# A change to a kernel

A Trainium2 kernel in raw Bass. Each change is traced through the code before it is run; then its result is given, and at the end why.

## The inputs

From the reference program:

~~~python
D_MODEL = 1024
BATCH = 1
SEQ = 512
DEPTH = 2
DEC_BATCH = 1
DEC_SEQ = 64
PAST_LEN = 128
CHUNK = 64
N_PAR_LAYERS = (DEPTH + 1) // 2
N_GM_LAYERS = DEPTH // 2
POOL_WINDOWS = (2, 4, 8, 16)
POOL_GROUPS = 4
POOL_GROUP_DIM = D_MODEL // 8
POOL_WIDTH = POOL_GROUPS * POOL_GROUP_DIM
POOL_STATE = max(POOL_WINDOWS) - 1
N_HEADS = 8
HEAD_DIM = D_MODEL // 16
N_KV_HEADS = 4
Q_PER_KV = N_HEADS // N_KV_HEADS
ATT_WIDTH = N_HEADS * HEAD_DIM
N_IDX_HEADS = 8
IDX_DIM = 64
TOPK_MAX = 256
Q_BLOCK = 128
ROPE_THETA = 500000.0
MIX_WIDTH = POOL_WIDTH + ATT_WIDTH
GM_CHUNK = 128
GM_HALF = D_MODEL
GM_GROUPS = 8
GM_GROUP_DIM = GM_HALF // GM_GROUPS
N_EXPERT_GROUPS = 4
EXPERTS_PER_GROUP = 8
N_EXPERTS = N_EXPERT_GROUPS * EXPERTS_PER_GROUP
TOPK_IN_GROUP = 2
D_EXPERT = D_MODEL // 4
MOE_BLOCK = 128
RMS_EPS = 1e-6
LN_EPS = 1e-5
kernel_name = "hybrid_pool_dsa_gmlp_hmoe_stream_step"
~~~

The reference program's inputs, by name, type and shape:

~~~text
x_prompt: float32 [1, 512, 1024]
x_sample: float32 [1, 64, 1024]
cache_k: float32 [1, 1, 128, 4, 64]
cache_v: float32 [1, 1, 128, 4, 64]
cache_idx_k: float32 [1, 1, 128, 64]
state_pool: float32 [1, 1, 15, 512]
norm_mix: float32 [2, 1024]
norm_ffn: float32 [2, 1024]
norm_final: float32 [1024]
par_w_in: float32 [1, 1024, 2120]
par_pool_w: float32 [1, 4, 128, 128]
par_pool_scale: float32 [1, 512]
par_w_out: float32 [1, 1024, 1024]
gm_w_in: float32 [1, 1024, 2048]
gm_ln_g: float32 [1, 1024]
gm_ln_b: float32 [1, 1024]
gm_ws: float32 [1, 8, 128, 128]
gm_bs: float32 [1, 8, 128]
gm_w_out: float32 [1, 1024, 1024]
moe_router_group: float32 [2, 1024, 4]
moe_router_expert: float32 [2, 1024, 32]
moe_w_gate: float32 [2, 32, 1024, 256]
moe_w_up: float32 [2, 32, 1024, 256]
moe_w_down: float32 [2, 32, 256, 1024]
~~~

## The kernel

This version passes the check below. Parts that the changes do not touch are left out, as marked.

~~~python
from contextlib import ExitStack
import numpy as np
import concourse.bass as bass
from concourse import mybir
F32 = mybir.dt.float32
BF16 = mybir.dt.bfloat16
I32 = mybir.dt.int32
U32 = mybir.dt.uint32
ALU = mybir.AluOpType
ACT = mybir.ActivationFunctionType
AX = mybir.AxisListType
P = 128
D = 1024
C = D // P
TP, TS = 512, 64
T = TP + TS
PAST = 128
ROWS = [P] * (TP // P) + [TS]
T0 = [P * j for j in range(len(ROWS))]
NT = len(ROWS)
PW_ = 512
# ... lines 22 to 28 left out
NE, EG, NGRP = 32, 8, 4
FE = 256
BLK = 64
PAIRS = NE * BLK // P
MAIN = NE * BLK
NOV = 18
NPB = PAIRS + NOV // 2
OOB = 1 << 15
# ... lines 37 to 44 left out
CON = {}
# ... lines 46 to 52 left out
def constants():
    con = np.zeros((P, NCON), np.float32)
    def put(name, a):
        lo, hi = CON[name]
# ... lines 57 to 80 left out
def build(nc, a, out):
    es = ExitStack()
    with es:
        sb = lambda name, shape, dt=F32: es.enter_context(nc.sbuf_tensor(name, shape, dt))
        sem = lambda name: es.enter_context(nc.semaphore(name))
        ps = [es.enter_context(nc.psum_tensor(f"bank{i}", [P, 512], F32)) for i in range(8)]
        dram = lambda name, shape, dt=F32: nc.dram_tensor(name, shape, dt, kind="Internal").ap()
        h_rows = [dram(f"h_rows{l}", [T, D]) for l in range(2)]
        y_rows = [dram(f"y_rows{l}", [2 * T, D]) for l in range(2)]
        x = sb("x", [P, NT, D])
        hT = sb("hT", [P, C, T])
        ring = sb("ring", [P, 24576])
        mid = sb("mid", [P, 7168])
        dw = sb("dw", [P, 2, C, 512])
# ... lines 95 to 103 left out
        tab = sb("tab", [P, NPB, 2], I32)
        m8 = sb("m8", [P, 8])
        gates = sb("gates", [P, NT, 2])
        gix = sb("gix", [P, 2, 2], I32)
        six = sb("six", [P, 2, 2], I32)
        ovf = sb("ovf", [P, NOV + 2], I32)
        def c_(name, n=None):
            lo, hi = CON[name]
# ... lines 112 to 119 left out
        qiT = cut(ring, 4 * T).rearrange("p (a t) -> p a t", a=4)
        kiT = cut(ring, TP)
        kiTs = cut(ring, PAST + TS)
        rl = cut(ring, 1024).rearrange("p (a n) -> p a n", a=2)
        pool_out = rl.rearrange("p a n -> p (a n)").rearrange("p (a n) -> p a n", a=2)
        sm = cut(ring, 1024).rearrange("p (a n) -> p a n", a=2)
        pr = cut(ring, 1024).rearrange("p (a n) -> p a n", a=2)
        pT = cut(ring, 1024).rearrange("p (a n) -> p a n", a=2)
        kdc = pT.rearrange("p a n -> p (a n)")[:, 0:640].rearrange("p (a n) -> p a n", a=5)
        kd = cut(ring, 1024).rearrange("p (b a n) -> p b a n", b=2, a=4)
        at[0] = 8192
        R = cut(ring, NT * QKV).rearrange("p (j n) -> p j n", j=NT)
        qT = cut(ring, 4 * T).rearrange("p (a t) -> p a t", a=4)
        kT = cut(ring, NKV * TP).rearrange("p (a t) -> p a t", a=NKV)
        kTs = cut(ring, NKV * (PAST + TS)).rearrange("p (a t) -> p a t", a=NKV)
        index = cut(ring, NT * TP).rearrange("p (j n) -> p j n", j=NT)
        vc = cut(ring, 256)
        kic = cut(ring, 64)
# ... lines 138 to 143 stand in the diff
        lng, lnb = ring[:, 21504:22528], ring[:, 22528:23552]
        wsm = ring[:, 23552:24576].rearrange("p (g n) -> p g n", g=8)
        hr = mid[:, 0:2048].rearrange("p (b n) -> p b n", b=2)
        junk = mid[:, 6144:7168]
        ckr = mid[:, 2048:2304]
        dT = mid[:, 0:4 * T].rearrange("p (g t) -> p g t", g=NG)
        line = mid[:, 2304:2304 + NG * LINE].rearrange("p (g t) -> p g t", g=NG)
        ta, tb = mid[:, 4728:4728 + LINE], mid[:, 4728 + LINE:4728 + 2 * LINE]
        rt = mid[:, 6144:6528].rearrange("p (a n) -> p a n", a=4)
        pw = mid[:, 6528:7040].rearrange("p (g n) -> p g n", g=NG)
        sp15 = sb("sp15", [HIST, 512])
        xg = hr
        xT = mid[:, 2048:4096].rearrange("p (b c n) -> p b c n", b=2, c=C)
# ... lines 157 to 163 stand in the diff
        def rcut(n, k=None):
            w = rq[:, rat[0]:rat[0] + n]
            rat[0] += n
# ... lines 167 to 172 left out
        lem = rcut(NT * NE, NT)
# ... lines 174 to 176 left out
        oh = [rcut(NT * NE, NT) for _ in range(2)]
        mbf = rcut(NT * NE // 2).bitcast(BF16).rearrange("p (j n) -> p j n", j=NT)
        cnt = rcut(NE)
        cnti = rcut(NE).bitcast(I32)
# ... lines 181 to 199 left out
        s_dw, s_dwf = [sem(f"dense_loaded{b}") for b in range(2)], sem("dense_used")
# ... lines 201 to 205 left out
        s_res = sem("residual_added")
# ... lines 207 to 220 left out
        s_tab, s_tabc = sem("slots_inverted"), sem("slot_tab_written")
        s_kvo, s_poo, s_gvo, s_out = sem("kv_out"), sem("pool_state_out"), sem("gm_v_out"), sem("y_out")
        s_wst, s_wsm, s_gps, s_gev = sem("ws_turned"), sem("ws_masked"), sem("gm_in_done"), sem("gelu_done")
# ... lines 224 to 230 stand in the diff
        s_xt, s_xte, s_gud = sem("x_turned"), sem("xT_copied"), sem("gate_up_done")
# ... lines 232 to 241 stand in the diff
        tasks = [("turn", 0)]
        tasks += [("proj", q, j) for q in (0, 1) for j in range(NT)]
        tasks += [("proj", 2, 0)] + [("turn", 1 + j) for j in range(NT)]
# ... lines 245 to 255 left out
        def _(sp):
            def dense(q):
                if q >= 2:
                    sp.wait_ge(s_dwf, q - 1)
                if q < 4:
                    lo = PW_ + order(q)
                    src = a["par_w_in"][0, :, lo:lo + QC].rearrange("(p c) n -> p c n", c=C)
                elif q == 4:
                    src = a["par_w_in"][0, :, 0:PW_].rearrange("(p c) n -> p c n", c=C)
                elif q < 7:
                    src = a["par_w_out"][0, :, (q - 5) * 512:(q - 4) * 512].rearrange("(c p) n -> p c n", c=C)
                elif q < 11:
                    lo = [1024, 1536, 0, 512][q - 7]
                    src = a["gm_w_in"][0, :, lo:lo + 512].rearrange("(p c) n -> p c n", c=C)
                else:
                    src = a["gm_w_out"][0, :, (q - 11) * 512:(q - 10) * 512].rearrange("(p c) n -> p c n", c=C)
                sp.dma_start(dw[:, q % 2, :, 0:src.shape[2]], src).then_inc(s_dw[q % 2], 16)
# ... lines 273 to 276 left out
                sp.dma_start(gain[:, :], src.partition_broadcast(P)).then_inc(s_gain, 16)
            def load_router(l):
                if l:
# ... lines 280 to 332 stand in the diff
            for j in range(1, 4):
                sp.dma_start(x[:, j, :], a["x_prompt"][0, P * j:P * j + P, :]).then_inc(s_xl[j], 16)
            sp.dma_start(x[0:TS, 4, :], a["x_sample"][0]).then_inc(s_xl[4], 16)
# ... lines 336 to 339 left out
            dense(0)
            dense(1)
# ... lines 342 to 347 left out
            for q in range(2, 7):
                dense(q)
            sp.wait_ge(s_rope, 2 * NT)
            for o, lo, w in ((2, OK_, 256), (3, OV, 256), (4, OKI, 64)):
                dst = out[o][0, 0] if o == 4 else out[o][0, 0].rearrange("t h d -> t (h d)")
                sp.dma_start(dst.rearrange("(j p) n -> p j n", p=P), R[:, 0:4, lo:lo + w]).then_inc(s_kvo, 16)
                dst = out[o + 4][0, 0] if o == 4 else out[o + 4][0, 0].rearrange("t h d -> t (h d)")
                sp.dma_start(dst, R[0:TS, 4, lo:lo + w]).then_inc(s_kvo, 16)
            sp.wait_ge(s_poe, 1)
            for k in range(2):
                sp.dma_start(out[5 + 4 * k][0, 0], pool_out[0:HIST, k, :]).then_inc(s_poo, 16)
            sp.wait_ge(s_kvo, 16 * 6)
# ... lines 360 to 369 stand in the diff
            combine(0)
            for b in range(2):
                sp.dma_start(*((lng, a["gm_ln_g"][0].partition_broadcast(P)) if b else
# ... lines 373 to 381 stand in the diff
            sp.wait_ge(s_ln, NT)
            sp.dma_start(out[10][0, 0], v[0:TS, 4, :]).then_inc(s_gvo, 16)
            dense(11)
# ... lines 385 to 391 stand in the diff
            combine(1)
            for j in range(NT):
                sp.wait_ge(s_h, 4 * NT + j + 1)
                dst = out[0][0, T0[j]:T0[j] + P, :] if j < 4 else out[1][0]
                sp.dma_start(dst, hr[0:ROWS[j], j % 2, :]).then_inc(s_hst[j % 2], 16)
# ... lines 397 to 400 left out
        def _(pool):
            done = [0]
            def link(ins):
                done[0] += 1
                ins.then_inc(s_pc, 1)
                pool.wait_ge(s_pc, done[0])
# ... lines 407 to 415 left out
            for g in range(NG):
                src, w = line[:, g, :], 1
                for i in range(g + 1):
                    dst = (ta, tb)[i % 2]
# ... lines 420 to 422 left out
                dst = (ta, tb)[(g + 1) % 2]
# ... lines 424 to 428 left out
            def carry(signal, to, before):
                pool.wait_ge(signal, before)
                pool.tensor_tensor(cell[:, to:to + 1], cell[:, 4:5], cell[:, 5:6], ALU.add).then_inc(signal, 1)
            def take_index(dst, l, i, n):
                pool.tensor_copy(dst, tab[:, bass.ds(i, 1), :].rearrange("p a v -> p (a v)")).then_inc(s_cry[l], 1)
                carry(s_cry[l], 2 * l, 2 * n + 1)
            def gather(l, i, b, n, turned=None):
                if turned is not None:
                    pool.wait_ge(s_xt, turned + PAIRS * l)
# ... lines 438 to 440 left out
            def scatter(l, i, b, n):
                pool.wait_ge(s_yea, i + 1 + PAIRS * l)
                pool.wait_ge(s_yed, i + 1 + PAIRS * l)
                take_index(six[:, b, :], l, i, n)
                pool.indirect_dma_start(y_rows[l], bass.IndirectOffsetOnAxis(ap=six[:, b, 1:2], axis=0), yb[:, b, :], None,
                                        bounds_check=2 * T - 1, oob_is_err=False).then_inc(s_sc[l][b], 16)
            for l in range(2):
                pool.wait_ge(s_tabc, l + 1)
# ... lines 449 to 455 left out
                    scatter(l, i, b, 2 * i + 3)
                with pool.Fori(0, PAIRS // 2 - 1) as r:
                    step(2 * r, 0)
# ... lines 459 to 476 stand in the diff
                        pool.wait_ge(o_sc[l], 16 * m + 16)
# ... lines 478 to 483 stand in the diff
            def copy(dst, src):
                return act.activation(dst, src, ACT.Copy)
            def norm(n):
                def square(j):
                    if n == 0:
                        act.wait_ge(s_xl[j], 16)
                    else:
                        act.wait_ge(s_res, [0, 10, 15, 25, 30][n] - NT + j + 1)
                    act.activation(junk[0:ROWS[j], :], x[0:ROWS[j], j, :], ACT.Square, scale=D ** -0.5,
                                   accum_out=st[0:ROWS[j], j:j + 1]).then_inc(s_ssq, 1)
                    act.wait_ge(s_ssq, NT * n + j + 1)
                    act.activation(st[0:ROWS[j], 5 + j:6 + j], st[0:ROWS[j], j:j + 1], ACT.Sqrt, bias=eps[0:ROWS[j], 0:1]).then_inc(s_rs, 1)
                def hT_copy(j):
                    act.wait_ge(s_tp, NT * n + j + 1)
                    for k in range(2):
                        ins = copy(hT[:, 4 * k:4 * k + 4, T0[j]:T0[j] + ROWS[j]],
                                   ps[2 * (j % 2) + k][:, :].rearrange("p (c t) -> p c t", c=4)[:, :, 0:ROWS[j]])
                    ins.then_inc(s_ht, 1)
                square(0)
                for j in range(NT):
                    if j + 1 < NT:
                        square(j + 1)
                    if n < 4:
                        hT_copy(j)
            act.wait_ge(s_eps, 2)
            norm(0)
            for task in tasks:
# ... lines 511 to 525 left out
                elif task[0] == "turn":
# ... lines 527 to 534 left out
                    elif i < 6:
                        j = i - 1
                        copy(qiT[:, :, T0[j]:T0[j] + ROWS[j]], b0[:, :, 0:ROWS[j]])
                        dst = kiT[:, T0[j]:T0[j] + P] if j < 4 else kiTs[:, PAST:PAST + TS]
                        copy(dst, b1[:, 0, 0:ROWS[j]]).then_inc(s_te, 1)
                    else:
                        j = i - 6
                        copy(qT[:, :, T0[j]:T0[j] + ROWS[j]], b0[:, :, 0:ROWS[j]])
                        dst = kT[:, :, T0[j]:T0[j] + P] if j < 4 else kTs[:, :, PAST:PAST + TS]
                        copy(dst, b1[:, :, 0:ROWS[j]]).then_inc(s_te, 1)
# ... lines 545 to 560 left out
            def probsT(u):
# ... lines 562 to 565 left out
                src, dst = (z.rearrange("p (c n) -> p c n", c=4) for z in (ps[u % 2][:, :], pT[:, u % 2, :]))
                if b < 4:
                    copy(dst[:, 0:b + 1, :], src[:, 0:b + 1, :]).then_inc(s_pte, 1)
                else:
                    copy(dst[:, 0, 0:TS], src[:, 0, 0:TS])
                    copy(dst[0:TS, 1, 0:TS], src[0:TS, 1, 0:TS]).then_inc(s_pte, 1)
            def heads(k):
                b, g = k // NKV, k % NKV
                act.wait_ge(s_pv, 2 * k + 2)
                copy(hT[:, 4 + g, T0[b]:T0[b] + ROWS[b]], ps[4 + k % 2][:, 0:ROWS[b]]).then_inc(s_oe, 1)
# ... lines 576 to 593 left out
            def experts(l):
# ... lines 595 to 597 left out
                def turned(i, b, first=False):
                    act.wait_ge(s_xt, i + 1 + PAIRS * l)
                    if not first:
                        act.wait_ge(s_gud, i - 1 + PAIRS * l)
# ... lines 602 to 604 left out
                def rest(i, b, g, first=False, last=False):
                    act.wait_ge(s_gud, i + 1 + PAIRS * l)
                    if not (first and b == 0):
                        act.wait_ge(s_hh, i + PAIRS * l)
                    act.activation(sg, ps[2 + b][:, 0:FE], ACT.Silu).then_inc(s_sg, 1)
                    if not (last and b == 1):
                        turned(i + 1, 1 - b, first and b == 0)
                    act.wait_ge(s_dd, i + 1 + PAIRS * l)
                    if not first:
                        act.wait_ge(s_sc[l][b], 16 * g)
# ... lines 615 to 625 left out
                with act.If(npairs > 0):
                    with act.Fori(0, npairs) as m:
                        act.wait_ge(o_t[l], m + 1)
                        for k in range(2):
                            ins = copy(xT[:, 0, 4 * k:4 * k + 4, :], ps[k][:, :].rearrange("p (c t) -> p c t", c=4))
                        ins.then_inc(o_te[l], 1)
                        act.wait_ge(o_gu[l], m + 1)
                        act.activation(sg, ps[2][:, 0:FE], ACT.Silu).then_inc(o_sg[l], 1)
# ... lines 634 to 671 left out
            norm(3)
            experts(1)
            norm(4)
        @block.vector
        def _(dve):
            done = [0]
            def link(ins):
                done[0] += 1
                ins.then_inc(s_dc, 1)
                dve.wait_ge(s_dc, done[0])
            def inverse_root(r, square, root, e, dst):
                link(dve.reciprocal(dst, root))
                link(dve.scalar_tensor_tensor(st[0:r, 60:61], square, e, dst, ALU.add, ALU.mult))
# ... lines 685 to 694 stand in the diff
                        if n < 4:
                            dve.wait_ge(s_tp, NT * n + j - 1)
                        if n in (1, 3, 4):
                            before = {1: 0, 3: 1, 4: 2}[n] * (3 - j % 2) + j // 2
                            dve.wait_ge(s_hst[j % 2], 16 * before)
                    dve.scalar_tensor_tensor(hr[0:r, j % 2, :], x[0:r, j, :], st[0:r, 14 + j:15 + j], gain[0:r, :],
                                             ALU.mult, ALU.mult).then_inc(s_h, 1)
            def rope(j, lo, nh, dup, dst_n):
                r = ROWS[j]
                hv = R[0:r, j, lo:lo + nh * HD].rearrange("p (h d) -> p h d", h=nh)
# ... lines 705 to 708 left out
                dve.tensor_tensor(t[0], x1, co, ALU.mult)
                dve.tensor_tensor(t[1], x2, si, ALU.mult)
                dve.tensor_tensor(t[2], x2, co, ALU.mult)
# ... lines 712 to 731 left out
            def index_add(b):
                r, n = ROWS[b], nkeys(b)
                acc = index[0:r, b, 0:n]
                for h in range(NIH):
# ... lines 736 to 738 left out
                    if h == 0:
                        dve.tensor_scalar(acc, rl[0:r, u % 2, 0:n], wi, None, ALU.mult).then_inc(s_ia, 1)
                    else:
                        dve.scalar_tensor_tensor(acc, rl[0:r, u % 2, 0:n], wi, acc, ALU.mult, ALU.add).then_inc(s_ia, 1)
                    dve.wait_ge(s_ia, u + 1)
            def top_k(b):
# ... lines 745 to 751 left out
                dve.tensor_scalar(acc, acc, 0.5 * (NEG_SEL + NEG_ADM), NEG, ALU.is_gt, ALU.mult).then_inc(s_mb, 1)
# ... lines 753 to 763 left out
            def masked(u):
# ... lines 765 to 773 left out
                dve.tensor_tensor_reduce(sm[0:r, u % 2, 0:n], ps[2 + u % 2][0:r, 0:n], index[0:r, b, 0:n], 1.0, -3.0e38,
                                         ALU.add, ALU.max, st[0:r, 20 + u % 2:21 + u % 2]).then_inc(s_sm, 1)
                dve.wait_ge(s_sm, u + 1)
                dve.tensor_scalar(st[0:r, 10 + u % 2:11 + u % 2], st[0:r, 20 + u % 2:21 + u % 2], -SCALE, None,
                                  ALU.mult).then_inc(s_nm, 1)
            def normed(u):
# ... lines 780 to 783 left out
                dve.tensor_scalar(pr[0:r, u % 2, 0:n], pr[0:r, u % 2, 0:n], st[0:r, 22 + u % 2:23 + u % 2], None,
                                  ALU.mult).then_inc(s_pr, 1)
# ... lines 786 to 790 left out
            def dense_out(k):
                for n in range(2 * NT):
# ... lines 793 to 796 left out
                    dve.tensor_tensor(xs, xs, ps[4 + n % 4][0:r, :], ALU.add).then_inc(s_res, 1)
            def route(l):
# ... lines 799 to 817 left out
                dve.tensor_tensor(mbf, oh[0], oh[1], ALU.add).then_inc(s_m, 1)
# ... lines 819 to 827 left out
                link(dve.scalar_tensor_tensor(slt, pp, float(BLK), dlt.unsqueeze(1).to_broadcast([P, NT, NE]), ALU.is_ge, ALU.mult))
                link(dve.tensor_tensor(slt, slt, pp, ALU.add))
                link(dve.tensor_tensor(slt, slt, bc("base"), ALU.add))
                for k in range(2):
                    link(dve.tensor_tensor(slo, slt, oh[k], ALU.mult))
                    link(dve.tensor_reduce(slf[:, :, k:k + 1], slo, AX.X, ALU.add))
# ... lines 834 to 840 left out
                link(dve.tensor_tensor(ohh, c_("iota")[:, 0:NPB].unsqueeze(1).to_broadcast([P, 2 * NT, NPB]),
                                       slh[:, 0].unsqueeze(2).to_broadcast([P, 2 * NT, NPB]), ALU.is_equal))
                parts = c_("parts", 2).rearrange("p h (a v) -> p h a v", v=2)
                for h in range(2):
# ... lines 845 to 850 stand in the diff
                link(dve.tensor_copy(ov2[:, NOV:NOV + 1], inc[:, NE - 1:NE]))
# ... lines 852 to 860 stand in the diff
                link(dve.tensor_tensor(gdf[:, :, 0:1], gdf[:, :, 0:1], gdf[:, :, 1:2], ALU.mult))
                link(dve.reciprocal(gates[:, :, 0:1], gdf[:, :, 0:1]))
                link(dve.tensor_tensor(gates[:, :, 1:2], gates[:, :, 0:1], gsm[:, :, 1:2], ALU.mult))
            def experts(l):
                def pair(i, b, g, first=False):
                    dve.wait_ge(s_sg, i + 1 + PAIRS * l)
                    if not (first and b == 0):
                        dve.wait_ge(s_ht2, i + PAIRS * l)
                    dve.tensor_tensor(hh, sg, ps[2 + b][:, FE:2 * FE], ALU.mult).then_inc(s_hh, 1)
                    dve.wait_ge(s_ht2, i + 1 + PAIRS * l)
                    if not first:
                        dve.wait_ge(s_dd, i - 1 + PAIRS * l)
                    dve.tensor_copy(hhT[:, b], ps[4][:, 0:256].rearrange("p (c n) -> p c n", c=2)).then_inc(s_hte, 1)
                    dve.wait_ge(s_dd, i + 1 + PAIRS * l)
                    if not first:
                        dve.wait_ge(s_sc[l][b], 16 * g)
                    dve.tensor_copy(yb[:, b, 0:512], ps[6][:, :]).then_inc(s_yed, 1)
                pair(0, 0, 0, True)
                pair(1, 1, 0, True)
                with dve.Fori(1, PAIRS // 2) as r:
                    pair(2 * r, 0, r)
                    pair(2 * r + 1, 1, r)
                dve.wait_ge(s_ovf, l + 1)
                npairs = dve.value_load(ovf[0:1, NOV + 1:NOV + 2], min_val=0, max_val=NOV // 2)
                with dve.If(npairs > 0):
                    with dve.Fori(0, npairs) as m:
                        dve.wait_ge(o_sg[l], m + 1)
                        dve.tensor_tensor(hh, sg, ps[2][:, FE:2 * FE], ALU.mult).then_inc(o_h[l], 1)
                        dve.wait_ge(o_ht[l], m + 1)
                        dve.tensor_copy(hhT[:, 0], ps[4][:, 0:256].rearrange("p (c n) -> p c n", c=2)).then_inc(o_hte[l], 1)
                        dve.wait_ge(o_d[l], m + 2)
# ... lines 892 to 904 stand in the diff
            dense_out(0)
            zero_logits(0)
# ... lines 907 to 913 stand in the diff
                                        c_("tri").unsqueeze(1).to_broadcast([P, 4, P]), ALU.mult)
            ins.then_inc(s_wsm, 1)
            dve.wait_ge(s_gml, 48)
            for j in range(NT):
# ... lines 918 to 924 left out
                dve.scalar_tensor_tensor(v[0:r, j, :], v[0:r, j, :], st[0:r, 36 + 2 * j:37 + 2 * j], lng[0:r, :], ALU.subtract, ALU.mult).then_inc(s_vc, 1)
# ... lines 926 to 928 left out
                dve.scalar_tensor_tensor(v[0:r, j, :], v[0:r, j, :], st[0:r, 51 + j:52 + j], lnb[0:r, :], ALU.mult, ALU.add).then_inc(s_ln, 1)
            def mix_out(j):
# ... lines 931 to 936 left out
                for k in range(2):
                    ins = dve.tensor_tensor(v[0:r, j, k * 512:k * 512 + 512].rearrange("p (g n) -> p g n", g=4),
                                            ps[2 * (j % 2) + k][0:r, :].rearrange("p (g n) -> p g n", g=4),
                                            gbias[0:r, 4 * k:4 * k + 4].unsqueeze(2).to_broadcast([r, 4, P]), ALU.add)
                ins.then_inc(s_mxe, 1)
                dve.wait_ge(s_mxe, j + 1)
            def gate(n):
# ... lines 944 to 947 left out
                dve.tensor_tensor(vs, vs, ut[0:r, n % 2, :], ALU.mult).then_inc(s_gu, 1)
# ... lines 949 to 952 left out
                gate(3 * NT + j)
            dense_out(1)
            zero_logits(1)
# ... lines 956 to 962 stand in the diff
                return pe.transpose(dst, src, ident[0:k, 0:k])
            def norm_turn(n, j):
                r = ROWS[j]
# ... lines 966 to 968 left out
                for c in range(C):
                    ins = turn(ps[2 * (j % 2) + c // 4][:, (c % 4) * P:(c % 4) * P + r], hr[0:r, j % 2, c:D:C], r)
# ... lines 971 to 976 left out
            for task in tasks:
                if task[0] == "proj":
# ... lines 979 to 989 left out
                    if j == NT - 1:
                        pe.wait_ge(s_pps, n + 1)
                        pe.nop().then_inc(s_dwf, 1)
                elif task[0] == "pool":
# ... lines 994 to 1002 left out
                    if m == 7:
                        pe.wait_ge(s_pps, n + 1)
                        pe.nop().then_inc(s_dwf, 1)
# ... lines 1006 to 1031 left out
                else:
# ... lines 1033 to 1038 left out
                    lo = 64 * (h % 2)
                    keys = kiTs if b == 4 else kiT
                    pe.matmul(ps[2 + u % 2][0:ROWS[b], 0:nkeys(b)], qiT[lo:lo + 64, h // 2, T0[b]:T0[b] + ROWS[b]],
                              keys[lo:lo + 64, 0:nkeys(b)], start=True, stop=True).then_inc(s_is, 1)
            def scores(u):
# ... lines 1044 to 1049 left out
                lo, g = 64 * (h % 2), h // 2
                keys = kTs if b == 4 else kT
                pe.matmul(ps[2 + u % 2][0:ROWS[b], 0:nkeys(b)], qT[lo:lo + 64, g, T0[b]:T0[b] + ROWS[b]],
                          keys[lo:lo + 64, g, 0:nkeys(b)], start=True, stop=True).then_inc(s_s, 1)
# ... lines 1054 to 1066 left out
            def values(u):
                b, h = u // NH, u % NH
                r, k2, lo = ROWS[b], u // 2, 64 * (h % 2)
# ... lines 1070 to 1100 left out
            def dense_out(k, ready):
                for n in range(2 * NT):
# ... lines 1103 to 1107 left out
                    if n >= 4:
                        pe.wait_ge(s_res, 15 * k + n - 3)
# ... lines 1110 to 1113 left out
                    if j == NT - 1:
                        pe.wait_ge(s_ops, 10 * k + n + 1)
                        pe.nop().then_inc(s_dwf, 1)
            def route(l):
# ... lines 1118 to 1133 left out
                for j in range(NT):
                    for i in range(j + 1):
                        k, r = ROWS[i], ROWS[j]
                        w = cbf[0:k, 0, 0:r] if i == j else cbf[0:k, 1, 0:r]
                        pe.matmul(ps[5][0:r, NE * j:NE * j + NE], w, mbf[0:k, i, :], start=(i == 0), stop=(i == j))
# ... lines 1139 to 1143 left out
                for i in range(2 * NT):
                    for h in range(2):
                        r = ROWS[i // 2]
                        ins = pe.matmul(ps[5][:, 192:192 + 2 * NPB], ohl[0:r, i, :], sval[0:r, h, i].rearrange("p q v -> p (q v)"),
                                        start=(i == 0 and h == 0), stop=(i == 2 * NT - 1 and h == 1))
                ins.then_inc(s_tab, 1)
            def experts(l):
                def turn_rows(b):
# ... lines 1152 to 1162 stand in the diff
                        ins = turn(ps[4][:, c * P:(c + 1) * P], hh[:, c:FE:2], P)
                    return ins
                def down(b):
                    for c in range(2):
                        for hf in range(2):
                            for k in range(2):
                                ins = pe.matmul(ps[6 + hf][64 * k:64 * k + 64, :], hhT[:, b, c, 64 * k:64 * k + 64],
                                                wdn[b][:, k, c, hf * 512:hf * 512 + 512], start=(c == 0), stop=(c == 1))
                    return ins
                def turned(i, b, g, first=False):
                    pe.wait_ge(s_xg[l][b], 16 * g)
# ... lines 1174 to 1185 stand in the diff
                    if not (first and b == 0):
                        pe.wait_ge(s_hte, i + PAIRS * l)
                    turn_hidden().then_inc(s_ht2, 1)
                    pe.wait_ge(s_wd[l][b], 32 * g)
                    pe.wait_ge(s_hte, i + 1 + PAIRS * l)
                    if not (first and b == 0):
                        pe.wait_ge(s_yea, i + PAIRS * l)
# ... lines 1193 to 1207 stand in the diff
                    with pe.Fori(0, npairs) as m:
# ... lines 1209 to 1219 stand in the diff
            def mixer_ready(n, j):
                if n < NT:
                    pe.wait_ge(s_oe, NKV * (j + 1))
# ... lines 1223 to 1235 left out
            def gm_in(n):
# ... lines 1237 to 1246 left out
                if j == NT - 1:
                    pe.wait_ge(s_gps, n + 1)
                    pe.nop().then_inc(s_dwf, 1)
# ... lines 1250 to 1301 left out
~~~

## The check

Each version is built for the chip and then run in the instruction-level simulator with its race detector on. The run must end, and the outputs must be finite and agree with the reference within bounds. A version can fail by a data race, a semaphore race, a deadlock, NaN or inf, wrong values, a read of memory that it has not written, or a refusal by the build. The simulator fills memory that was never written with NaN and refuses most reads of bytes that still belong to an earlier tile.

## Change 1, to the kernel above

~~~diff
--- before.py
+++ after.py
@@ -138,6 +138,7 @@
         kdi = cut(ring, 256).rearrange("p (b n) -> p b n", b=2)
         assert at[0] <= 24576
         wgu = [ring[:, 12288 * b:12288 * b + 8192].rearrange("p (e c n) -> p e c n", e=2, c=C) for b in range(2)]
+        wgu.append(dw)
         wdn = [ring[:, 12288 * b + 8192:12288 * b + 12288].rearrange("p (e c n) -> p e c n", e=2, c=2) for b in range(2)]
         ut = ring[:, 20480:21504].rearrange("p (b n) -> p b n", b=2)
         wsr = ring[:, 20480:21504].rearrange("p (g n) -> p g n", g=8)
@@ -157,7 +158,7 @@
         yb = mid[:, 4096:6144].rearrange("p (b n) -> p b n", b=2)
         sg, hh = mid[:, 6144:6400], mid[:, 6400:6656]
         hhT = mid[:, 6656:7168].rearrange("p (b c n) -> p b c n", b=2, c=2)
-        cb = mid[:, 0:4096].rearrange("p (b k n) -> p b k n", b=2, k=2)
+        cb = ring[:, 10240:20480].rearrange("p (j k n) -> p j k n", j=NT, k=2)
         v = mid[:, 2048:7168].rearrange("p (j n) -> p j n", j=NT)
         rq = hT[:, :, :].rearrange("p c t -> p (c t)")
         rat = [0]
@@ -224,7 +225,7 @@
         s_ln, s_mx, s_mxe, s_gu, s_gt, s_gte = (sem("v_normed"), sem("mixed"), sem("mixed_copied"), sem("gated"),
                                                sem("gated_turned"), sem("gated_copied"))
         L2 = range(2)
-        s_wgu = [[sem(f"gate_up_loaded{l}{b}") for b in range(2)] for l in L2]
+        s_wgu = [[sem(f"gate_up_loaded{l}{b}") for b in range(3)] for l in L2]
         s_wd = [[sem(f"down_loaded{l}{b}") for b in range(2)] for l in L2]
         s_xg = [[sem(f"gathered{l}{b}") for b in range(2)] for l in L2]
         s_sc = [[sem(f"scattered{l}{b}") for b in range(2)] for l in L2]
@@ -232,10 +233,10 @@
         s_sg, s_hh, s_ht2 = sem("silu_done"), sem("hidden"), sem("hidden_turned")
         s_hte, s_dd, s_yea, s_yed = sem("hiddenT"), sem("down_done"), sem("y_by_act"), sem("y_by_dve")
         s_moe = [sem(f"moe_done{l}") for l in L2]
-        s_cl = [[sem(f"y_loaded{l}{b}") for b in range(2)] for l in L2]
+        s_cl = [sem(f"y_loaded{j}") for j in range(NT)]
         s_cry, o_cry = ([sem(f"{n}{l}") for l in L2] for n in ("carried", "ov_carried"))
-        o_w, o_xg, o_t, o_te, o_gu = ([sem(f"ov_{n}{l}") for l in L2] for n in
-                                      ("weights", "gathered", "turned", "xT", "gate_up"))
+        o_wgu, o_wd, o_xg, o_t, o_te, o_gu = ([sem(f"ov_{n}{l}") for l in L2] for n in
+                                              ("gate_up_loaded", "down_loaded", "gathered", "turned", "xT", "gate_up"))
         o_sg, o_h, o_ht, o_hte, o_d, o_y, o_sc = ([sem(f"ov_{n}{l}") for l in L2] for n in
                                                   ("silu", "hidden", "hid_turned", "hiddenT", "down", "y", "scattered"))
         IDX_TILES = [1, 2, 3, 4]
@@ -280,53 +281,61 @@
                     sp.wait_ge(s_lg, 1)
                 sp.dma_start(wr[:, :, 0:4], a["moe_router_group"][l].rearrange("(p c) n -> p c n", c=C)).then_inc(s_wr, 16)
                 sp.dma_start(wr[:, :, 4:36], a["moe_router_expert"][l].rearrange("(p c) n -> p c n", c=C)).then_inc(s_wr, 16)
-            def gate_up(l, e, dst, signal):
-                sp.dma_start(dst[:, :, 0:FE], a["moe_w_gate"][l, e].rearrange("(p c) n -> p c n", c=C)).then_inc(signal, 16)
-                sp.dma_start(dst[:, :, FE:2 * FE], a["moe_w_up"][l, e].rearrange("(p c) n -> p c n", c=C)).then_inc(signal, 16)
-            def down(l, e, dst, signal):
-                sp.dma_start(dst, a["moe_w_down"][l, e].rearrange("(p c) n -> p c n", c=2)).then_inc(signal, 16)
-            def pair_gu(l, i, b):
+            def gate_ups(l, e0, dst, signal, ks=(0, 1)):
+                for k in ks:
+                    for lo, w in ((0, "moe_w_gate"), (FE, "moe_w_up")):
+                        sp.dma_start(dst[:, k, :, lo:lo + FE], a[w][l, bass.ds(e0 + k, 1)]
+                                     .rearrange("e (p c) n -> p (e c) n", c=C)).then_inc(signal, 16)
+            def downs(l, e0, dst, signal):
                 for k in range(2):
-                    gate_up(l, 2 * i + k, wgu[b][:, k], s_wgu[l][b])
-            def pair_dn(l, i, b):
-                for k in range(2):
-                    down(l, 2 * i + k, wdn[b][:, k], s_wd[l][b])
+                    sp.dma_start(dst[:, k], a["moe_w_down"][l, bass.ds(e0 + k, 1)]
+                                 .rearrange("e (p c) n -> p (e c) n", c=2)).then_inc(signal, 16)
             def store_rows(n, l):
                 for j in range(NT):
                     sp.wait_ge(s_h, NT * n + j + 1)
                     sp.dma_start(h_rows[l][T0[j]:T0[j] + ROWS[j], :], hr[0:ROWS[j], j % 2, :]).then_inc(s_hst[j % 2], 16)
             def experts(l):
-                def pair(i, b):
-                    sp.wait_ge(s_gud, i - 1 + PAIRS * l)
-                    for k in range(2):
-                        e = 2 * i + k
-                        sp.dma_start(wgu[b][:, k, :, 0:FE], a["moe_w_gate"][l, bass.ds(e, 1)].rearrange("e (p c) n -> p (e c) n", c=C)).then_inc(s_wgu[l][b], 16)
-                        sp.dma_start(wgu[b][:, k, :, FE:2 * FE], a["moe_w_up"][l, bass.ds(e, 1)].rearrange("e (p c) n -> p (e c) n", c=C)).then_inc(s_wgu[l][b], 16)
+                def gu(i, b):
+                    sp.wait_ge(s_gud, i - 2 + PAIRS * l)
+                    gate_ups(l, 2 * i, wgu[b], s_wgu[l][b])
+                def dn(i, b):
                     sp.wait_ge(s_dd, i - 1 + PAIRS * l)
-                    for k in range(2):
-                        sp.dma_start(wdn[b][:, k], a["moe_w_down"][l, bass.ds(2 * i + k, 1)].rearrange("e (p c) n -> p (e c) n", c=2)).then_inc(s_wd[l][b], 16)
-                with sp.Fori(1, PAIRS // 2) as r:
-                    pair(2 * r, 0)
-                    pair(2 * r + 1, 1)
+                    downs(l, 2 * i, wdn[b], s_wd[l][b])
+                gu(3, 0)
+                with sp.Fori(1, PAIRS // 2 - 1) as r:
+                    dn(2 * r, 0)
+                    gu(2 * r + 2, 1)
+                    dn(2 * r + 1, 1)
+                    gu(2 * r + 3, 0)
+                dn(PAIRS - 2, 0)
+                dn(PAIRS - 1, 1)
+                if l == 0:
+                    for q in (7, 8):
+                        dense(q)
                 sp.wait_ge(s_ovf, l + 1)
                 npairs = sp.value_load(ovf[0:1, NOV + 1:NOV + 2], min_val=0, max_val=NOV // 2)
                 with sp.If(npairs > 0):
                     with sp.Fori(0, npairs) as m:
                         sp.wait_ge(o_d[l], m + 1)
-                        for k in range(2):
-                            e = sp.value_load(ovf[0:1, bass.ds(2 * m + k, 1)], min_val=0, max_val=NE - 1)
-                            sp.dma_start(wgu[0][:, k, :, 0:FE], a["moe_w_gate"][l, bass.ds(e, 1)].rearrange("e (p c) n -> p (e c) n", c=C)).then_inc(o_w[l], 16)
-                            sp.dma_start(wgu[0][:, k, :, FE:2 * FE], a["moe_w_up"][l, bass.ds(e, 1)].rearrange("e (p c) n -> p (e c) n", c=C)).then_inc(o_w[l], 16)
-                            sp.dma_start(wdn[0][:, k], a["moe_w_down"][l, bass.ds(e, 1)].rearrange("e (p c) n -> p (e c) n", c=2)).then_inc(o_w[l], 16)
+                        es_ = [sp.value_load(ovf[0:1, bass.ds(2 * m + k, 1)], min_val=0, max_val=NE - 1) for k in range(2)]
+                        for k, e in enumerate(es_):
+                            for lo, w in ((0, "moe_w_gate"), (FE, "moe_w_up")):
+                                sp.dma_start(wgu[1][:, k, :, lo:lo + FE], a[w][l, bass.ds(e, 1)]
+                                             .rearrange("e (p c) n -> p (e c) n", c=C)).then_inc(o_wgu[l], 16)
+                        for k, e in enumerate(es_):
+                            sp.dma_start(wdn[0][:, k], a["moe_w_down"][l, bass.ds(e, 1)]
+                                         .rearrange("e (p c) n -> p (e c) n", c=2)).then_inc(o_wd[l], 16)
                 with sp.Else():
                     pass
+            def third_pair(l):
+                for k in (1, 0):
+                    sp.wait_ge(s_dwf, 6 * (l + 1) + 1 - k)
+                    gate_ups(l, 4, wgu[2], s_wgu[l][2], (k,))
             def combine(l):
                 sp.wait_ge(s_moe[l], 1)
                 for j in range(NT):
-                    if j >= 2:
-                        sp.wait_ge(s_res, 15 * l + 10 + j - 1)
-                    sp.dma_start(cb[0:ROWS[j], j % 2], y_rows[l][2 * T0[j]:2 * (T0[j] + ROWS[j]), :]
-                                 .rearrange("(p k) n -> p k n", k=2)).then_inc(s_cl[l][j % 2], 16)
+                    sp.dma_start(cb[0:ROWS[j], j], y_rows[l][2 * T0[j]:2 * (T0[j] + ROWS[j]), :]
+                                 .rearrange("(p k) n -> p k n", k=2)).then_inc(s_cl[j], 16)
             sp.dma_start(x[:, 0, :], a["x_prompt"][0, 0:P, :]).then_inc(s_xl[0], 16)
             sp.dma_start(con[:, :], a["con"]).then_inc(s_con, 16)
             load_gain(0)
@@ -360,10 +369,9 @@
             sp.wait_ge(s_poo, 16 * 2)
             sp.wait_ge(s_pv, NU)
             for i in range(2):
-                pair_gu(0, i, i)
-                pair_dn(0, i, i)
-            dense(7)
-            dense(8)
+                gate_ups(0, 2 * i, wgu[i], s_wgu[0][i])
+                downs(0, 2 * i, wdn[i], s_wd[0][i])
+            third_pair(0)
             store_rows(1, 0)
             load_gain(2)
             experts(0)
@@ -373,9 +381,10 @@
                                (lnb, a["gm_ln_b"][0].partition_broadcast(P)))).then_inc(s_gml, 16)
             sp.dma_start(wsr, a["gm_ws"][0].rearrange("g t s -> t g s")).then_inc(s_gml, 16)
             load_router(1)
-            pair_gu(1, 0, 0)
-            pair_dn(1, 0, 0)
-            pair_gu(1, 1, 1)
+            gate_ups(1, 0, wgu[0], s_wgu[1][0])
+            sp.wait_ge(s_res, 15)
+            downs(1, 0, wdn[0], s_wd[1][0])
+            gate_ups(1, 2, wgu[1], s_wgu[1][1])
             load_gain(3)
             dense(9)
             dense(10)
@@ -385,7 +394,8 @@
             dense(12)
             sp.wait_ge(s_gt, NT)
             sp.wait_ge(s_gu, 2 * NT)
-            pair_dn(1, 1, 1)
+            downs(1, 2, wdn[1], s_wd[1][1])
+            third_pair(1)
             store_rows(3, 1)
             load_gain(4)
             experts(1)
@@ -459,18 +469,17 @@
                     step(2 * r + 1, 1)
                 scatter(l, PAIRS - 2, 0, 2 * PAIRS - 2)
                 scatter(l, PAIRS - 1, 1, 2 * PAIRS - 1)
-                for b in range(2):
-                    pool.wait_ge(s_sc[l][b], 16 * PAIRS // 2)
                 pool.wait_ge(s_ovf, l + 1)
                 npairs = pool.value_load(ovf[0:1, NOV + 1:NOV + 2], min_val=0, max_val=NOV // 2)
                 with pool.If(npairs > 0):
                     with pool.Fori(0, npairs) as m:
-                        for dst in (gix, six):
-                            pool.tensor_copy(dst[:, 0, :], tab[:, bass.ds(m + PAIRS, 1), :].rearrange("p a v -> p (a v)")).then_inc(o_cry[l], 1)
-                        carry(o_cry[l], 2 * l + 1, 5 * m + 2)
+                        pool.tensor_copy(gix[:, 0, :], tab[:, bass.ds(m + PAIRS, 1), :].rearrange("p a v -> p (a v)")).then_inc(o_cry[l], 1)
+                        carry(o_cry[l], 2 * l + 1, 5 * m + 1)
                         pool.indirect_dma_start(xg[:, 0, :], None, h_rows[l], bass.IndirectOffsetOnAxis(ap=gix[:, 0, 0:1], axis=0),
                                                 bounds_check=T - 1, oob_is_err=False).then_inc(o_xg[l], 16)
+                        pool.wait_ge(s_sc[l][0], 16 * PAIRS // 2)
                         pool.wait_ge(o_y[l], 2 * m + 2)
+                        pool.tensor_copy(six[:, 0, :], tab[:, bass.ds(m + PAIRS, 1), :].rearrange("p a v -> p (a v)")).then_inc(o_cry[l], 1)
                         carry(o_cry[l], 2 * l + 1, 5 * m + 3)
                         pool.indirect_dma_start(y_rows[l], bass.IndirectOffsetOnAxis(ap=six[:, 0, 1:2], axis=0), yb[:, 0, :], None,
                                                 bounds_check=2 * T - 1, oob_is_err=False).then_inc(o_sc[l], 16)
@@ -478,6 +487,8 @@
                         carry(o_cry[l], 2 * l + 1, 5 * m + 4)
                 with pool.Else():
                     pass
+                for b in range(2):
+                    pool.wait_ge(s_sc[l][b], 16 * PAIRS // 2)
                 pool.nop().then_inc(s_moe[l], 1)
         @block.scalar
         def _(act):
@@ -685,10 +696,14 @@
                 link(dve.tensor_tensor(st[0:r, 60:61], st[0:r, 60:61], dst, ALU.mult))
                 link(dve.tensor_scalar(st[0:r, 60:61], st[0:r, 60:61], -0.5, 1.5, ALU.mult, ALU.add))
                 link(dve.tensor_tensor(dst, dst, st[0:r, 60:61], ALU.mult))
-            def norm(n):
+            def norm(n, first=None):
+                if first:
+                    first(0)
                 dve.wait_ge(s_gain, 16 * (n + 1))
                 for j in range(NT):
                     r = ROWS[j]
+                    if first and j + 1 < NT:
+                        first(j + 1)
                     dve.wait_ge(s_rs, NT * n + j + 1)
                     inverse_root(r, st[0:r, j:j + 1], st[0:r, 5 + j:6 + j], 1e-6, st[0:r, 14 + j:15 + j])
                     if j >= 2:
@@ -845,6 +860,9 @@
                     for k in range(2):
                         ins = dve.tensor_tensor(sval[:, h, :, :, k], ohh, parts[:, h, :, k:k + 1].to_broadcast([P, 2 * NT, NPB]), ALU.mult)
                 ins.then_inc(s_slot, 1)
+                dve.wait_ge(s_tab, l + 1)
+                dve.tensor_scalar(tab[:, :, :], ps[5][:, 192:192 + 2 * NPB].rearrange("p (q v) -> p q v", v=2), float(OOB), None,
+                                  ALU.add).then_inc(s_tabc, 1)
                 link(dve.tensor_tensor(ov1, c_("iota")[:, 0:NOV].unsqueeze(2).to_broadcast([P, NOV, NE]), inc.unsqueeze(1).to_broadcast([P, NOV, NE]), ALU.is_ge))
                 link(dve.tensor_reduce(ov2[:, 0:NOV].unsqueeze(2), ov1, AX.X, ALU.add))
                 link(dve.tensor_scalar(ov2[:, 0:NOV], ov2[:, 0:NOV], float(NE - 1), None, ALU.min))
@@ -852,9 +870,6 @@
                 link(dve.tensor_scalar(ov2[:, NOV + 1:NOV + 2], inc[:, NE - 1:NE], 1.0, None, ALU.add))
                 link(dve.tensor_copy(ovf[:, :], ov2))
                 dve.tensor_scalar(ovf[:, NOV + 1:NOV + 2], ovf[:, NOV + 1:NOV + 2], 1, None, ALU.logical_shift_right).then_inc(s_ovf, 1)
-                dve.wait_ge(s_tab, l + 1)
-                dve.tensor_scalar(tab[:, :, :], ps[5][:, 192:192 + 2 * NPB].rearrange("p (q v) -> p q v", v=2), float(OOB), None,
-                                  ALU.add).then_inc(s_tabc, 1)
                 dve.wait_ge(s_ge, l + 1)
                 link(dve.tensor_reduce(gdf[:, :, 0:1], gex, AX.X, ALU.add))
                 link(dve.tensor_scalar(gdf[:, :, 1:2], gsm[:, :, 1:2], 1.0, None, ALU.add))
@@ -892,13 +907,13 @@
                         dve.tensor_copy(yb[:, 0, 0:512], ps[6][:, :]).then_inc(o_y[l], 1)
                 with dve.Else():
                     pass
-                for j in range(NT):
-                    r = ROWS[j]
-                    dve.wait_ge(s_cl[l][j % 2], 16 * (j // 2 + 1))
-                    link(dve.scalar_tensor_tensor(x[0:r, j, :], cb[0:r, j % 2, 0, :], gates[0:r, j, 0:1], x[0:r, j, :],
-                                                  ALU.mult, ALU.add))
-                    dve.scalar_tensor_tensor(x[0:r, j, :], cb[0:r, j % 2, 1, :], gates[0:r, j, 1:2], x[0:r, j, :],
-                                             ALU.mult, ALU.add).then_inc(s_res, 1)
+            def combine(l, j):
+                r = ROWS[j]
+                dve.wait_ge(s_cl[j], 16 * (l + 1))
+                link(dve.scalar_tensor_tensor(x[0:r, j, :], cb[0:r, j, 0, :], gates[0:r, j, 0:1], x[0:r, j, :],
+                                              ALU.mult, ALU.add))
+                dve.scalar_tensor_tensor(x[0:r, j, :], cb[0:r, j, 1, :], gates[0:r, j, 1:2], x[0:r, j, :],
+                                         ALU.mult, ALU.add).then_inc(s_res, 1)
             def zero_logits(l):
                 dve.wait_ge(s_res, 15 * l + 10)
                 dve.memset(ps[4][64:P, 144:180], 0.0).then_inc(s_lz, 1)
@@ -907,7 +922,7 @@
             norm(1)
             route(0)
             experts(0)
-            norm(2)
+            norm(2, lambda j: combine(0, j))
             dve.wait_ge(s_wst, 1)
             for k in range(2):
                 ins = dve.tensor_tensor(wsm[:, 4 * k:4 * k + 4, :], ps[k][:, :].rearrange("p (g n) -> p g n", g=4),
@@ -956,7 +971,7 @@
             norm(3)
             route(1)
             experts(1)
-            norm(4)
+            norm(4, lambda j: combine(1, j))
         @block.tensor
         def _(pe):
             def turn(dst, src, k):
@@ -1152,11 +1167,11 @@
                     for c in range(C):
                         ins = turn(ps[c // 4][:, (c % 4) * P:(c % 4 + 1) * P], xg[:, b, c:D:C], P)
                     return ins
-                def up(b):
+                def up(b, w):
                     for c in range(C):
                         for k in range(2):
                             ins = pe.matmul(ps[2 + b][64 * k:64 * k + 64, :], xT[:, b, c, 64 * k:64 * k + 64],
-                                            wgu[b][:, k, c, :], start=(c == 0), stop=(c == C - 1))
+                                            w[:, k, c, :], start=(c == 0), stop=(c == C - 1))
                     return ins
                 def turn_hidden():
                     for c in range(2):
@@ -1174,12 +1189,12 @@
                     if not first:
                         pe.wait_ge(s_xte, i + PAIRS * l)
                     turn_rows(b).then_inc(s_xt, 1)
-                def pair(i, b, g, first=False, last=False):
-                    pe.wait_ge(s_wgu[l][b], 64 * g)
+                def pair(i, b, g, w, gw, first=False, last=False):
+                    pe.wait_ge(s_wgu[l][w], 64 * gw)
                     pe.wait_ge(s_xte, i + 1 + PAIRS * l)
                     if not first:
                         pe.wait_ge(s_hh, i - 1 + PAIRS * l)
-                    up(b).then_inc(s_gud, 1)
+                    up(b, wgu[w]).then_inc(s_gud, 1)
                     if not (last and b == 1):
                         turned(i + 1, 1 - b, g + b)
                     pe.wait_ge(s_hh, i + 1 + PAIRS * l)
@@ -1193,15 +1208,17 @@
                         pe.wait_ge(s_yed, i + PAIRS * l)
                     down(b).then_inc(s_dd, 1)
                 turned(0, 0, 1, True)
-                pair(0, 0, 1, True)
-                pair(1, 1, 1, True)
-                with pe.Fori(1, PAIRS // 2 - 1) as r:
-                    pair(2 * r, 0, r + 1)
-                    pair(2 * r + 1, 1, r + 1)
-                pair(PAIRS - 2, 0, PAIRS // 2)
+                pair(0, 0, 1, 0, 1, first=True)
+                pair(1, 1, 1, 1, 1, first=True)
+                pair(2, 0, 2, 2, 1)
+                pair(3, 1, 2, 0, 2)
+                with pe.Fori(2, PAIRS // 2 - 1) as r:
+                    pair(2 * r, 0, r + 1, 1, r)
+                    pair(2 * r + 1, 1, r + 1, 0, r + 1)
+                pair(PAIRS - 2, 0, PAIRS // 2, 1, PAIRS // 2 - 1)
                 pe.wait_ge(s_dd, PAIRS - 1 + PAIRS * l)
                 pe.nop().then_inc(o_d[l], 1)
-                pair(PAIRS - 1, 1, PAIRS // 2, last=True)
+                pair(PAIRS - 1, 1, PAIRS // 2, 0, PAIRS // 2, last=True)
                 pe.wait_ge(s_ovf, l + 1)
                 npairs = pe.value_load(ovf[0:1, NOV + 1:NOV + 2], min_val=0, max_val=NOV // 2)
                 with pe.If(npairs > 0):
@@ -1209,11 +1226,12 @@
                         pe.wait_ge(o_xg[l], 16 * m + 16)
                         turn_rows(0).then_inc(o_t[l], 1)
                         pe.wait_ge(o_te[l], m + 1)
-                        pe.wait_ge(o_w[l], 96 * m + 96)
-                        up(0).then_inc(o_gu[l], 1)
+                        pe.wait_ge(o_wgu[l], 64 * m + 64)
+                        up(0, wgu[1]).then_inc(o_gu[l], 1)
                         pe.wait_ge(o_h[l], m + 1)
                         turn_hidden().then_inc(o_ht[l], 1)
                         pe.wait_ge(o_hte[l], m + 1)
+                        pe.wait_ge(o_wd[l], 32 * m + 32)
                         down(0).then_inc(o_d[l], 1)
                 with pe.Else():
                     pass
~~~

### Trace

1. The hunks, in order.
 - `wgu.append(dw)` adds a third gate/up buffer over `dw`.
 - `cb` moves from `mid` to `ring[:, 10240:20480]`, with one slot per row tile.
 - `s_wgu` gains a third semaphore, `s_cl` becomes one per tile, and `o_w` splits into `o_wgu` and `o_wd`.
 - On SP, the loaders become `gate_ups` and `downs`, the expert loop is regrouped into `gu` and `dn`, and dense 7 and 8 move into `experts(0)`. Overflow gate/up goes to `wgu[1]`, `third_pair` is new, and `combine` loses its `s_res` wait.
 - The SP main sequence prefetches three pairs and waits for `s_res` 15 before the layer-1 `downs`.
 - On Pool, the `s_sc` waits move, and the overflow `six` copy moves after `o_y`.
 - On DVE, `norm` takes a `first` callback, the `tab` write moves ahead of `ov1`, and `combine` becomes a per-tile function.
 - On PE, `pair` takes a buffer `w` and a count `gw`, and the overflow uses `wgu[1]`.

2. Shapes. `dw` is [P, 2, C, 512], so `w[:, k, c, :]` has the form of the two ring views. `cb` takes 5 × 2 × 1024 = 10240 columns, and 10240 + 10240 = 20480 fits the slice. Both hold.

3. Does `third_pair` overwrite dense weights still in use? `dense(q)` fills `dw[:, q % 2]`. For l=0 the last odd load is q=5, released at `s_dwf` 6, and the last even one is q=6, released at 7. The waits `6 * (l + 1) + 1 - k` give 6 for k=1 and 7 for k=0. For l=1, q=11 and q=12 need 12 and 13, which are the values given. The refill by dense 7 and 8 comes after `dn(PAIRS - 1, 1)`, which waits `s_dd` ≥ 14. Pair 2 has read `wgu[2]` long before that, because PE starts and completes matmuls in program order.

4. The buffer map on PE: pair 0 uses w0 (count 1), pair 1 w1 (1), pair 2 w2 (1), pair 3 w0 (2). From `pair(2 * r, 0, r + 1, 1, r)` with r=2, pair 4 uses w1 (2) and pair 5 w0 (3). With r=6, pair 12 uses w1 (6) and pair 13 w0 (7). Pair 14 uses w1 (7) and pair 15 w0 (8). SP loads w0 by the initial load, `gu(3)`, then `gu(5)` to `gu(15)`: eight loads. w1 takes the initial load and `gu(4)` to `gu(14)`: seven. The counts agree.

5. Does the reuse wait in `gu` protect each buffer? It reads `sp.wait_ge(s_gud, i - 2 + PAIRS * l)`, and `up(b, wgu[w]).then_inc(s_gud, 1)` makes the value j+1 when pair j is done. A value of i-2 therefore means that pairs 0 to i-3 are done.
 - `gu(3, 0)`: the last reader of w0 is pair 0, so 1 is needed and 1 is waited for.
 - `gu(4, 1)`: the last reader is pair 1, so 2 is needed and 2 is waited for.
 - `gu(5, 0)`: the last reader of w0 is pair 3, so 4 is needed but only 3 is waited for.
 - `gu(6, 1)`: the last reader is pair 4, so 5 is needed but 4 is waited for.
 - `gu(15, 0)`: the last reader is pair 13, so 14 is needed but 13 is waited for.
 The third buffer serves pair 2 only. From pair 5 on, two buffers alternate under a wait of distance three.

6. Can another SP wait cover `gu(5, 0)`? In trip r=1 SP runs `dn(2, 0)` (`s_dd` ≥ 1), `gu(4, 1)`, `dn(3, 1)` (`s_dd` ≥ 2) and then `gu(5, 0)`. `s_dd` 2 says that pair 1's down is finished. Pair 3's `up` is issued after pair 2's down on PE, so neither condition reaches it. Once pair 2's `up` completes, SP may start the DMAs of expert pair 5 into `wgu[0]`. Pair 3 has not yet read its weights from there.

7. Is the earlier load ordered either? `gu(3)` is four DMAs into the same bytes, and SP never waits on `s_wgu[0]`. Only PE does, at pair 3, through `pe.wait_ge(s_wgu[l][w], 64 * gw)` with 128. The Trainium skill's page "DMA: Bandwidth & Descriptors" says that DMAs through one engine or queue are not ordered in their writes and that only the completion semaphore orders them. So `gu(5)` is unordered both with `gu(3)`'s writes and with pair 3's matmul reads. Its increments can also mix into the count of 128. That is a semaphore fault too, but the write conflict begins as soon as the DMA runs, before its completion increment.

8. The down weights: `dn(i, b)` waits `s_dd` ≥ i-1, meaning pairs 0 to i-2 are done, and the last reader of `wdn[b]` is pair i-2. This distance is right, which underlines that `gu` is one short.

9. Pool overflow. `o_cry` per trip: copy gives 5m+1, carry 5m+2, `six` copy 5m+3, carry 5m+4, last carry 5m+5; each `before` matches. The wait `s_sc[l][0]` now comes after the gather. DVE writes `yb[:, 0, 0:512]` after `o_d` m+2 alone, and no printed DVE wait in the overflow covers pair 14's scatter still reading `yb[:, 0]`. That is a second possible data race, if `npairs` is above 0; whether the inputs reach it is not shown.

10. Overflow loads: `o_d`'s first increment follows `s_dd` ≥ PAIRS-1, so pair 14 is finished with `wgu[1]` and `wdn[0]`. `o_wgu` gets 4 × 16 = 64 per trip and `o_wd` 32, matching the PE waits.

11. Combine: SP waits `s_moe`, and Pool raises it only after both `s_sc` waits. `s_cl[j]` reaches 16(l+1), as DVE waits. The new `sp.wait_ge(s_res, 15)` guards the `cb` bytes under `wdn[0]` and `wgu[1]`: 10 dense additions plus 5 combine additions. `gate_ups(1, 0, wgu[0])` touches columns 0 to 8191, outside `cb`.

12. The moved `tab` write: `s_tab` comes from PE after `s_slot`, which DVE has already signalled, so no cycle appears.

13. Weighing: the fault of steps 5 to 7 lies on the unconditional path of the first expert layer, at `gu(5, 0)`, and recurs for every later pair. The overflow race depends on the inputs and comes later. Misordered weight counts and wrong values would follow from the same fault, but the first report expected is the unordered write into `wgu[0]`. The forecast is a data race.

Verdict before the run: it fails with a data race (chance of passing: 4 in 100).

### Result

The version failed with a data race.

~~~text
RaceCondition: Single-core race (core 0)
WRITE(ring) without proper synchronization with prior op WRITE(ring) that updates gate_up_loaded00 to 80, but this WRITE only waited on gate_up_loaded00 >= 64. Both are SDMA packets (numbered per (queue, engine) ring, over the whole run, in the order their producers registered them): prior is packets on HWDGE queue of SP (qSPDynamicHW) engines 0,1,2,3,4,5,6,7,8,9,10,11,12,13,14,15 (#54 on engine 0); current is packets on HWDGE queue of SP (qSPDynamicHW) engines 0,1,2,3,4,5,6,7,8,9,10,11,12,13,14,15 (#66 on engine 0): same ring (engine 0), but no packet from #54 up to (not including) #66 carrie [cut]
Prior Instruction I-127 :  SP DMACopy wait:S[gate_up_done]>=1 out=[dt.float32@ring_set:[[24576, 128], [512, 8], [1, 256]]] in=[dt.float32@in_moe_w_gate_set+1572864:[[256, 1024], [1, 1], [1, 256]]] queue=qSPDynamicHW mode=Copy oob_is_err=True cce_op=AluOpType.bypass single_packet=False ant_dge_precooked=False  update:S[gate_up_loaded00]+=16
Current Instruction I-200 :  SP DMACopy out=[dt.float32@ring_set:[[24576, 128], [512, 8], [1, 256]], R64[SP_bcreg0_lo:SP_bcreg0_hi]] in=[dt.float32@in_moe_w_gate_set:R[SP_tmp_198][[256, 1024], [1, 1], [1, 256]], R64[SP_bcreg0_lo:SP_bcreg0_hi]] queue=qSPDynamicHW mode=Copy oob_is_err=True cce_op=AluOpType.bypass single_packet=False ant_dge_precooked=False  update:S[gate_up_loaded00]+=16
~~~

## Trying a fix

Steps 5 to 7 found it: I-127, the prior write raising `gate_up_loaded00` to 80, is in `gu(3, 0)`. I-200 is in `gu(5, 0)`, which needs `s_gud` 4 and gets 3, so only 64 is covered. Step 9's `yb` hazard gets its scatter wait on ACT.

~~~diff
--- before.py
+++ after.py
@@ -296,11 +296,11 @@
                     sp.dma_start(h_rows[l][T0[j]:T0[j] + ROWS[j], :], hr[0:ROWS[j], j % 2, :]).then_inc(s_hst[j % 2], 16)
             def experts(l):
-                def gu(i, b):
-                    sp.wait_ge(s_gud, i - 2 + PAIRS * l)
+                def gu(i, b, back=1):
+                    sp.wait_ge(s_gud, i - back + PAIRS * l)
                     gate_ups(l, 2 * i, wgu[b], s_wgu[l][b])
                 def dn(i, b):
                     sp.wait_ge(s_dd, i - 1 + PAIRS * l)
                     downs(l, 2 * i, wdn[b], s_wd[l][b])
-                gu(3, 0)
+                gu(3, 0, 2)
                 with sp.Fori(1, PAIRS // 2 - 1) as r:
                     dn(2 * r, 0)
@@ -642,4 +642,5 @@
                         ins.then_inc(o_te[l], 1)
                         act.wait_ge(o_gu[l], m + 1)
+                        act.wait_ge(s_sc[l][0], 16 * PAIRS // 2)
                         act.activation(sg, ps[2][:, 0:FE], ACT.Silu).then_inc(o_sg[l], 1)
                         act.wait_ge(o_d[l], m + 2)
~~~

`gu(5, 0)` now waits for pair 3's `up`, which follows PE's wait for 128; later loads do likewise. `gu(4, 1)` waits for 3, and pair 2 needs nothing issued after it, so no cycle appears. The Silu wait for 128 on `s_sc[l][0]` orders both halves of overflow `yb` after pair 14's scatter, DVE through `o_sg`. The remaining risk is a hidden fault in left-out lines or in the moved `cb`. Chance of passing: 83 in 100.

The patched version passed the check.

The run confirms the repair of the `wgu` reuse; the patched version was not run on a chip. It adds more order than needed: `gu(4, 1)` waits for 3 where 2 suffices, so that load can no longer start before pair 2's `up` is done. The wait on ACT cures no race, since "Step 9's `yb` hazard" is already ordered through `o_xg`. "Both halves" guesses at ACT's left-out copy, and no run tested that hunk alone.

## Why change 1 failed

The Trainium skill's page "DMA: Bandwidth & Descriptors" gives the rule: DMAs on one queue are not ordered in their writes, and only a completion semaphore orders them. Before the change, buffers alternated strictly: pair i waited for `s_gud` i-1, which covered pair i-2's reads and, through PE's weight wait, its load. A chip could be harmed too: pair 5's weights could land before pair 3 has read its own.

The trace in hindsight. Steps 5 to 7 decided it. The result confirms the conflict with the `gu(3, 0)` write; the read conflict with PE follows from the code and is not named in the message.

Step 9 is false in "no printed DVE wait in the overflow covers pair 14's scatter still reading". `dve.wait_ge(o_d[l], m + 2)` follows, through PE and `o_xg`, the overflow gather, which Pool issues after that scatter. In each ring the gather's later write comes after the scatter's earlier read, and the Trainium skill's DMA page says that on Pool's path all 16 engines post their increment, so the full count covers every ring. The "overflow race" that step 13 weighs falls with it. Whether the overflow path ran is not shown.

Step 12 rested on a PE wait in left-out lines.

To carry over. When a prefetch moves buffers from a two-deep to a partly three-deep rotation, name the last reader of each buffer for every load, and check that the waits before the load cover that reader and, through it, the buffer's earlier load. A distance that fits the first loads of the rotation need not fit the later ones.
